# A change to a kernel

A Trainium2 kernel in Tile. Each change is traced through the code before it is run; then its result is given, and at the end why.

## The inputs

From the reference program:

~~~python
D_MODEL = 1024
BATCH = 1
SEQ = 512
DEPTH = 2
GRID_W = 64
CTX_LEN = 256
N_MIXERS = 2
FF_HIDDEN = 2816
RW_HEAD = 64
RW_HEADS = D_MODEL // RW_HEAD
DECAY_LORA = 64
AAA_LORA = 64
GATE_LORA = 160
HY_N_FILT = 2
HY_BANDS = 16
HY_EMB = 2 * HY_BANDS + 1
HY_HID = 64
HY_FAST_DECAY = 0.3
HY_SLOW_DECAY = 1.5
HY_TARGET = 1e-2
NORM_EPS = 1e-6
GN_EPS = 64e-5
N_RWKV = (DEPTH + N_MIXERS - 1) // N_MIXERS
N_HYENA = DEPTH // N_MIXERS
kernel_name = 'hybrid_rwkv7_hyena_diffusion_block'
F32 = jnp.float32
_first_inputs = setup_inputs
~~~

The reference program's inputs, by name, type and shape:

~~~text
x: float32 [1, 512, 1024]
c: float32 [1, 1024]
ctx: float32 [1, 256, 1024]
c_ctx: float32 [1024]
mod_w: float32 [2, 1024, 9216]
mod_b: float32 [2, 9216]
norm_g: float32 [2, 3, 1024]
ffn_w_gu: float32 [2, 2, 1024, 5632]
ffn_w_down: float32 [2, 2, 2816, 1024]
rw_mix: float32 [1, 6, 1024]
rw_w_rkv: float32 [1, 3, 1024, 1024]
rw_w_o: float32 [1, 1024, 1024]
rw_w0: float32 [1, 2, 1024]
rw_w1: float32 [1, 2, 1024, 64]
rw_w2: float32 [1, 2, 64, 1024]
rw_a0: float32 [1, 2, 1024]
rw_a1: float32 [1, 2, 1024, 64]
rw_a2: float32 [1, 2, 64, 1024]
rw_g1: float32 [1, 1024, 160]
rw_g2: float32 [1, 160, 1024]
rw_k_k: float32 [1, 1024]
rw_k_a: float32 [1, 1024]
rw_r_k: float32 [1, 16, 64]
rw_ln_g: float32 [1, 1024]
rw_ln_b: float32 [1, 1024]
hy_w_in: float32 [1, 1024, 3072]
hy_conv_w: float32 [1, 3, 3072]
hy_conv_b: float32 [1, 3072]
hy_f_w1: float32 [1, 33, 64]
hy_f_b1: float32 [1, 64]
hy_f_freq: float32 [1, 2, 64]
hy_f_w2: float32 [1, 64, 64]
hy_f_b2: float32 [1, 64]
hy_f_w3: float32 [1, 64, 2048]
hy_deltas: float32 [1, 2, 1024]
hy_bias: float32 [1, 2, 1024]
hy_w_out: float32 [1, 1024, 1024]
final_g: float32 [1024]
~~~

## The kernel

This version passes the check below. Parts that the changes do not touch are left out, as marked.

~~~python
import math
from contextlib import ExitStack
import numpy as np
import concourse.bass as bass
import concourse.tile as tile
from concourse import mybir
F32 = mybir.dt.float32
F32R = mybir.dt.float32r
I32 = mybir.dt.int32
AF = mybir.ActivationFunctionType
ALU = mybir.AluOpType
AX = mybir.AxisListType
PSUM = bass.MemoryType.PSUM
DRAM = bass.MemoryType.DRAM
P = 128
D = 1024
DT = D // P
F = 2816
FT = F // P
TL = 512
TC = 256
# ... lines 22 to 30 stand in the diff
MXP = 2
MK = {ET.DVE, ET.Activation}
MKN = (2, 2, 2, 2, 0, 3, 3, 2)
MKO = 5
KW = 5
PQ = 3
# ... lines 37 to 49 stand in the diff
HALVES = [(0, TL // 2, "l"), (TL // 2, TL // 2, "l")]
_PV = (
    ["c", "cctx"]
    + [f"modb{i}{k}" for i in range(2) for k in range(9)]
    + [f"ng{i}{s}" for i in range(2) for s in range(3)]
    + ["fg"]
# ... lines 56 to 85 left out
def shape_constants():
    r = np.arange(P)
    parts = {}
    parts["ident"] = np.eye(P)
    parts["bo64"] = (r[:, None] // 64 == r[None] // 64) / 64.0
    sel = np.zeros((P, DT, 16))
    for m in range(DT):
        sel[r, m, 2 * m + r // 64] = 1.0
    parts["sel16"] = sel.reshape(P, P)
    s = r % 64
    t = np.arange(64)
    parts["tri"] = np.stack(
        [s[:, None] < t, s[:, None] <= t, s[:, None] > t, s[:, None] >= t], 1
    ).reshape(P, 2 * P)
# ... lines 100 to 105 stand in the diff
    o = 0
    for n, a in parts.items():
        CST[n] = (o, a.shape[1])
        o += a.shape[1]
    CST["all"] = (0, o)
    cst = np.concatenate([a.astype(np.float32) for a in parts.values()], axis=1)
    selT = np.zeros((48, DT, P), np.float32)
# ... lines 113 to 133 left out
def host_arrays(I):
    I = {k: np.asarray(v) for k, v in I.items()}
    A = {}
    A["xT"] = I["x"][0].T
    A["ctxT"] = I["ctx"][0].T
    v = pv_vectors(I)
    A["pv"] = np.concatenate([v[n].reshape(DT, P).T for n in _PV], axis=1)
    A["mod_w"] = I["mod_w"]
    A["wgu"] = I["ffn_w_gu"].reshape(4, D, 2 * F)
# ... lines 143 to 148 stand in the diff
    A["wa2"] = np.concatenate([wa2, wa2], axis=1)
    A["g1"] = I["rw_g1"][0]
    A["g2"] = I["rw_g2"][0]
    A["win"] = I["hy_w_in"][0]
    A["wout"] = I["hy_w_out"][0]
    A["fw1"] = I["hy_f_w1"][0]
    A["fw2"] = I["hy_f_w2"][0]
    A["fw3"] = I["hy_f_w3"][0]
    A["fsm"] = np.stack(
        [I["hy_f_b1"][0], I["hy_f_freq"][0, 0], I["hy_f_b2"][0], I["hy_f_freq"][0, 1]], axis=1
# ... lines 159 to 164 stand in the diff
        assert a.dtype == np.float32
    return A
class Norm:
    def __init__(self, K, X, i, s, segs):
        self.K, self.X, self.i, self.s, self.segs = K, X, i, s, segs
        self.acc, self.y, self.pb = ([None] * len(segs) for _ in range(3))
    def tile(self, tag, shape, h, bufs=1):
        return self.K.gnp.tile(shape, F32, tag=f"{tag}{h}", name=self.K.nm(tag), bufs=bufs)
    def sq(self, h, m):
        nc = self.K.nc
        o, w, _ = self.segs[h]
        src = self.X[m][:, o : o + w]
# ... lines 177 to 188 left out
        pt = self.K.sps(nt)
# ... lines 190 to 195 left out
    def bcast(self, h):
# ... lines 197 to 200 left out
        pt = self.K.sps(w)
# ... lines 202 to 205 left out
        self.pb[h] = self.tile("nacc", [P, w], h)[:, :w]
        nc.scalar.copy(self.pb[h], pt)
    def scaled(self, h, m, dst, gain):
        o, w, _ = self.segs[h]
# ... lines 210 to 213 left out
    def parts(self, pool, h, m, hi, lo):
        nc = self.K.nc
        o, w, _ = self.segs[h]
        gain, shift = self.mod(h)
        t = pool.tile([P, 512], F32, tag="nx", name=self.K.nm("nx"))[:, :w]
        self.scaled(h, m, t, gain)
        nc.scalar.activation(hi[:, o : o + w], t, AF.Identity, bias=shift[:, m : m + 1])
        nc.vector.scalar_tensor_tensor(
            lo[:, o : o + w], t, shift[:, m : m + 1], hi[:, o : o + w].bitcast(F32), ALU.add, ALU.subtract
        )
    def shifted(self, h, m, t):
        gain, shift = (v[:, m : m + 1] for v in self.mod(h))
        self.K.nc.scalar.activation(t, t, AF.Identity, scale=gain, bias=shift)
class K:
    def __init__(self, tc, A, ctx):
        self.tc, self.nc, self.A, self.ctx = tc, tc.nc, A, ctx
        self.cp = self.pool("const", 1)
        self.psp = None
        self.rawp = None
        self.splp = None
        self.dram = ctx.enter_context(tc.tile_pool(name="scratch", bufs=1, space=DRAM))
        self.bg = []
        self.uid = 0
    def pool(self, name, bufs, ctx=None):
        return (ctx or self.ctx).enter_context(self.tc.tile_pool(name=name, bufs=bufs))
    def psum(self, cx, bufs=8):
        self.psp = cx.enter_context(self.tc.tile_pool(name="psum", bufs=bufs, space=PSUM))
        self.sps = self.ps
    def raw_pool(self, cx, raw=2):
# ... lines 243 to 245 left out
    def split_pool(self, cx, bufs=3, raw=2):
        self.raw_pool(cx, raw)
        self.splp = self.pool("spl", bufs, cx)
    def nm(self, s):
        self.uid += 1
        return f"{s}_{self.uid}"
    def ps(self, w=512):
        return self.psp.tile([P, 512], F32, tag="ps", name=self.nm("ps"))[:, :w]
    def const(self, name, shape, dt=F32):
        return self.cp.tile(shape, dt, tag=name, name=name)
    def consts(self):
        nc, A = self.nc, self.A
        self.pvt = self.const("pv", [P, NPV])
# ... lines 259 to 266 left out
        self.cs = self.const("cs", [P, DT, 2])
        for j, n in enumerate(("c", "cctx")):
            nc.scalar.activation(self.cs[:, :, j], self.pv(n), AF.Silu)
    def c(self, n):
        o, w = CST[n]
        return self.cst[:, o : o + w]
    def pv(self, n):
        return self.pvt[:, PVI[n] : PVI[n] + DT]
# ... lines 275 to 292 left out
    def gate(self, who, i, s):
        return self.der_slot(who, i, s, 1)
# ... lines 295 to 300 left out
        raw = self.modp.tile([P, D], F32, tag="mraw", name=self.nm("mraw"), bufs=self.nmod)
# ... lines 302 to 314 left out
        row = self.modp.tile([2, D], F32, tag="mrow", name=self.nm("mrow"))
        for n in range(2):
            nc.scalar.copy(row[:, n * 512 : (n + 1) * 512], acc[n][:2, :])
        pt = self.ps(2 * DT)
# ... lines 319 to 349 left out
        for _ in range(n):
# ... lines 351 to 359 left out
    def plan(self, loads):
        self.wplan = list(loads)
        self.wq = []
        self.wfetch(self.nraw - 1)
    def wfetch(self, n):
        while self.wplan and len(self.wq) < n:
            src, k, cols, rows = self.wplan.pop(0)
            raw = self.rawp.tile([P, 2048], F32, tag="raw", name=self.nm("raw"))[:rows, : k * cols]
            raw = raw.rearrange("p (a c) -> p a c", a=k)
            self.nc.sync.dma_start(raw, src.rearrange("(a p) c -> p a c", p=rows))
            self.wq.append((raw, k, cols, rows))
    def wload(self):
        raw, n, cols, rows = self.wq.pop(0)
# ... lines 373 to 387 left out
        nc.tensor.matmul(out, wh, xh, start=start, stop=False)
        nc.tensor.matmul(out, wh, xl, start=False, stop=False)
        nc.tensor.matmul(out, wl, xh, start=False, stop=stop)
    def split(self, hi, lo, src, pool=False):
        self.nc.scalar.copy(hi, src)
        (self.nc.gpsimd if pool else self.nc.vector).tensor_tensor(lo, src, hi.bitcast(F32), ALU.subtract)
    def rsqrt(self, pool, v, shape, bufs=None, tags=("rsy", "rst")):
        nc = self.nc
        y = pool.tile(shape, F32, tag=tags[0], name=self.nm("rsy"), bufs=bufs)
        t = pool.tile(shape, F32, tag=tags[1], name=self.nm("rst"), bufs=bufs)
        self.rsqrt_into(y, t, v)
        return y
    def rsqrt_into(self, y, t, v):
        nc = self.nc
        nc.vector.tensor_scalar(y.bitcast(I32), v.bitcast(I32), 1, None, ALU.logical_shift_right)
        nc.vector.tensor_scalar(y.bitcast(I32), y.bitcast(I32), -1, 0x5F3759DF, ALU.mult, ALU.add)
        for _ in range(3):
# ... lines 405 to 411 stand in the diff
            wh, wl = W[m // 2]
            c = slice((m % 2) * P, (m % 2 + 1) * P)
            pt = self.ps(w)
            for k in range(n):
                self.mm3(pt, wh[k][:, c], wl[k][:, c], xh[k][:, o : o + w], xl[k][:, o : o + w], k == 0, k == n - 1)
            post(m, pt, o, w, h)
            nxt.sq(h, m)
        W[0] = self.wload()
# ... lines 420 to 432 stand in the diff
                nxt.stat(0)
            elif p == 1:
                nxt.bcast(0)
    def head(self, pool, tp, nrm, W):
        hh, hl = ([pool.tile([P, W], F32R, tag=f"{n}{m}", name=self.nm(n)) for m in range(DT)] for n in ("hh", "hl"))
        done = set()
        def parts(h):
            if h < len(nrm.segs) and h not in done:
                done.add(h)
                nrm.stat(h)
                nrm.bcast(h)
                for m in range(DT):
                    nrm.parts(tp, h, m, hh[m], hl[m])
        def prods(ws, seg, hs):
            o0, w0, _ = seg
            pts = [self.ps(w0) for _ in ws]
            for h in hs:
                parts(h)
                o, w, _ = nrm.segs[h]
# ... lines 452 to 463 left out
    def ffn(self, X, segs, i, s, f, parts, nrm, nxt, first=None):
        nc, tc = self.nc, self.tc
        W = sum(w for _, w, _ in segs)
        with ExitStack() as cx:
# ... lines 468 to 475 left out
            tp = self.pool("fft", 2, cx)
# ... lines 477 to 488 left out
            def post(m, pt, o, w, h):
                nc.vector.scalar_tensor_tensor(
                    X[m][:, o : o + w], pt, gates[nxt.segs[h][2]][:, m : m + 1], X[m][:, o : o + w], ALU.mult, ALU.add
                )
# ... lines 493 to 499 left out
            for n in parts:
                dh, dl = [], []
                for jp in range(j0, j0 + n, 2):
# ... lines 503 to 507 left out
                    cs = [slice(jj * P, (jj + 1) * P) for jj in range(2)]
# ... lines 509 to 531 left out
                for mp in range(0, DT, 2):
                    wh, wl = self.wload()
                    for m in (mp, mp + 1):
                        c = slice((m % 2) * P, (m % 2 + 1) * P)
                        for o, w, who in segs:
# ... lines 537 to 540 left out
                            nc.vector.scalar_tensor_tensor(
                                X[m][:, o : o + w], pt, gates[who][:, m : m + 1], X[m][:, o : o + w], ALU.mult, ALU.add
                            )
                    self.bg_step(2)
    def scratch(self, name, shape):
        return self.dram.tile(shape, F32, tag=name, name=name)
# ... lines 547 to 556 stand in the diff
        nm = lambda n, x: n + "".join(map(str, x))
        self.S_A = {x: self.scratch(nm("S_A", x), [6, P, NP, 2, 64]) for x in gd}
        self.S_K = {x: self.scratch(nm("S_K", x), [6, P, NP, 2, 64]) for x in gd}
    def head_rows(self, pool, tag, ri, n, nt, pad):
        nc = self.nc
        out = pool.tile([48, nt * P], F32R, tag=tag, name=self.nm(tag), bufs=1)
        pad = pad[:, : nt * 48].rearrange("p (a c) -> p a c", a=nt)
        nc.gpsimd.memset(pad, 0.0)
        for o in (0, 32):
            nc.scalar.copy(pad[:, :, o : o + n], ri)
        for j0 in range(0, nt, 4):
            k = min(4, nt - j0)
            pt = self.ps(k * P)
            for j in range(k):
                nc.tensor.transpose(pt[:48, j * P : (j + 1) * P], pad[:, j0 + j, :], self.ident)
            c = slice(j0 * P, (j0 + k) * P)
            nc.scalar.copy(out[:, c], pt[:48])
            nc.vector.tensor_sub(out[32:48, c], pt[32:48], out[32:48, c].bitcast(F32))
        return out
    def rwkv_proj(self, X, nrm, xclose):
        nc = self.nc
        A = self.A
        for m in range(DT):
            nc.sync.dma_start(self.S_x[m], X[m][:, :TL])
        with ExitStack() as cx:
            self.psq = cx.enter_context(self.tc.tile_pool(name="psq", bufs=PQ, space=PSUM))
# ... lines 583 to 586 left out
            raw = self.rawp.tile([P, 2048], F32, tag="raw", name=self.nm("raw"))[:48, :D]
# ... lines 588 to 637 left out
                    a = xp.tile([P, TA], F32R, tag="xh", name=self.nm("xh"))[:, :W]
                    b = xp.tile([P, TA], F32R, tag="xl", name=self.nm("xl"))[:, :W]
# ... lines 640 to 663 left out
            def first(wh, wl, ccs):
# ... lines 665 to 667 left out
                for q, (o, w, _) in enumerate(both):
# ... lines 669 to 674 left out
                    lo = lambda m: nc.vector.tensor_tensor(
# ... lines 676 to 802 left out
                a = xp.tile([P, TA], F32R, tag="xh", name=self.nm("gh"))[:rows, :TL]
                b = xp.tile([P, TA], F32R, tag="xl", name=self.nm("gl"))[:rows, :TL]
# ... lines 805 to 819 left out
    def rwkv_prep(self, bp):
        nc = self.nc
        cE = 0.5 * math.exp(-0.5)
        W = TA // 2
# ... lines 824 to 826 left out
        def ps(w):
            return self.psq.tile([P, 512], F32, tag="pq", name=self.nm("pq"))[:, :w]
        def T(tag, w=W, bufs=2):
            return bp.tile([P, W], F32, tag=tag, name=self.nm(tag), bufs=bufs)[:, :w]
# ... lines 831 to 874 left out
        def middle(s):
# ... lines 876 to 881 left out
            for d in range(2):
# ... lines 883 to 908 left out
                for hh in range(2):
                    h_ = slice(hh * 64, hh * 64 + 64)
# ... lines 911 to 937 left out
        for i in range(n + 2):
            gens = []
            if 0 <= i - 2:
                gens.append(back(items[i - 2]))
            if 0 <= i - 1 < n:
                gens.append(middle(items[i - 1]))
            if i < n:
                gens.append(front(items[i]))
# ... lines 946 to 959 stand in the diff
        def flat(ap):
            n = len(ap.shape)
            if n == 3:
# ... lines 963 to 981 stand in the diff
            KK = T([P, 2, NP, 2, 64], "KK", 2)
            for hh in range(2):
                nc.gpsimd.memset(AG[hr[1 - hh], :, hh], 0.0)
                nc.sync.dma_start(
                    AG[hr[hh], :, hh].rearrange("p c a s t -> p c (a s t)"),
                    self.S_A[x][c, hr[hh]].rearrange("c p a s t -> p c (a s t)"),
                )
# ... lines 989 to 1029 stand in the diff
            Hu = T([P, NP, 64], "Hu", RKT) if ns == 2 else None
            sc = self.psc.tile([P, NP, 2, 2, 64], F32, tag="sc", name=self.nm("sc"))
            for p_ in range(NP):
                nc.tensor.matmul(
# ... lines 1034 to 1043 stand in the diff
                    ALU.mult,
                )
                if ns == 2:
                    nc.scalar.copy(Hu[h_], sc[h_, :, hh, 1, :])
                    if hh == 1:
                        nc.gpsimd.tensor_tensor(
                            Hu, Hu, tri[:, d, 1].unsqueeze(1).to_broadcast([P, NP, 64]), ALU.mult
# ... lines 1051 to 1053 left out
        def lanes(t):
            Bcc = t["Bc"].rearrange("p c a t -> p (c a) t")
            lin = self.dram.tile([64, 1024], F32, tag=f"lin{t['i'] % 2}", name=self.nm("lin"))
            for hb in range(4):
                nc.sync.dma_start(
                    bass.AP(lin.tensor, lin.offset + hb * 16384, [(32, 32), (1024, 16), (1, 32)]),
                    Bcc[hb * 32 : hb * 32 + 32, :, (hb % 2) * 32 : (hb % 2) * 32 + 32],
                )
            t["lin"] = lin
        def lanes2(t):
            lin = t["lin"]
            L = T([P, 32, 32], "L", 2)
            nc.sync.dma_start(flat(L), bass.AP(lin.tensor, lin.offset, [(0, 2), (1024, 64), (1, 1024)]))
            Dl = T([P, 16, 32], "Dl", 2)
            nc.scalar.copy(flat(Dl), self.c("id32"))
            t["L"] = (L, Dl)
        def invert(t):
# ... lines 1071 to 1128 left out
        def off1(t):
            lrs, hrs, lc, hc = halves(t["d"])
            XTc = t["XT"].rearrange("p c a t -> p (c a) t")
            Bcc = t["Bc"].rearrange("p c a t -> p (c a) t")
            Dlo = T([P, 16, 32], "Dlo", 1)
            NX = Dlo
            px = self.ps().rearrange("p (a t) -> p a t", a=16)
            for hh in range(2):
                nc.vector.transpose(Dlo[lrs[hh]], XTc[lrs[hh], :, lc])
            for cp in range(16):
                for hh in range(2):
                    nc.tensor.matmul(px[hrs[hh], cp], Bcc[lrs[hh], cp, hc], Dlo[lrs[hh], cp], start=True, stop=True)
            for hh in range(2):
                nc.scalar.copy(NX[hrs[hh]], px[hrs[hh]])
            t["NX"] = NX
        def off2(t):
            lrs, hrs, lc, hc = halves(t["d"])
            XTc = t["XT"].rearrange("p c a t -> p (c a) t")
            NX = t["NX"]
            px = self.ps().rearrange("p (a t) -> p a t", a=16)
            for cp in range(16):
                for hh in range(2):
# ... lines 1151 to 1282 stand in the diff
                    return
        def drain(gen):
            for _ in gen:
# ... lines 1286 to 1293 stand in the diff
            if x is not None:
                count[0] += 1
                while count[1] < 2 * N and 2 * count[1] < count[0] + LDA:
# ... lines 1297 to 1429 stand in the diff
            self.rwkv_scratch()
            mp = self.midp = self.pool("mid", 1, cx)
            self.rk32 = mp.tile([P, DT], F32, tag="rk32", name="rk32")
            nc.vector.tensor_scalar(self.rk32, self.pv("r_k"), 32.0, None, ALU.mult)
            self.omka = mp.tile([P, DT], F32, tag="omka", name="omka")
            nc.vector.tensor_scalar(self.omka, self.pv("k_a"), -0.5, 1.0, ALU.mult, ALU.add)
            self.hka = mp.tile([P, DT], F32, tag="hka", name="hka")
# ... lines 1437 to 1441 left out
            for d in range(2):
                nc.vector.tensor_scalar(self.hw0[:, d], self.pv(f"w0{d}"), 0.5, None, ALU.mult)
                nc.vector.tensor_scalar(self.ha0[:, d], self.pv(f"a0{d}"), 0.5, None, ALU.mult)
            self.PC = mp.tile([P, DT, 2, NC], F32, tag="PC", name="PC")
            with ExitStack() as c2:
                mp = self.midp = self.pool("mid2", 1, c2)
                self.midw, self.mida = (
                    [mp.tile([P, TA], F32R, tag=f"{n}{d}", name=f"{n}{d}") for d in range(2)] for n in ("mw", "ma")
# ... lines 1450 to 1464 stand in the diff
        A = self.A
        TWO_PI = 2 * math.pi
        c1 = float(np.float32(6.28125))
        c2 = float(np.float32(np.float32((TWO_PI - c1) * 2**20).astype(np.int32) * 2.0**-20))
        c3 = float(np.float32(TWO_PI - c1 - c2))
        MAGIC = 1.5 * 2**23
        LIM = float(np.nextafter(np.float32(math.pi), np.float32(0)))
        def load(n, shape):
            t = sp.tile(shape, F32, tag=n, name=n)
            nc.sync.dma_start(t, A[n])
            return t
# ... lines 1476 to 1492 left out
        pt = ps()
# ... lines 1494 to 1496 left out
        pt = ps()
# ... lines 1498 to 1500 left out
        wp = mkwp()
        for n in range(2):
            for hf in range(2):
# ... lines 1504 to 1518 left out
                for q in range(2):
                    G = wp.tile([P, 6, 512], F32, tag="G", name=self.nm("G"))
# ... lines 1521 to 1550 left out
        raw = self.rawp.tile([P, 2048], F32, tag="raw", name=self.nm("raw"))[:, : n * cols].rearrange("p (a c) -> p a c", a=n)
# ... lines 1552 to 1556 left out
    def hyena(self, X, nrm, xclose, newX):
        nc = self.nc
        A = self.A
# ... lines 1560 to 1567 left out
        with ExitStack() as cx:
# ... lines 1569 to 1642 left out
            def spectra(n, hf, vt, Z):
                for q in range(2):
                    G = gp.tile([P, 6 - 2 * q, 512], F32, tag=f"G{q}", name=self.nm("G"))
# ... lines 1646 to 1694 left out
            def conv(n, hf):
                Z = {}
# ... lines 1697 to 1720 left out
            def post(m, pt, o, w, h):
                nc.vector.scalar_tensor_tensor(
                    X[m][:, o : o + w], pt, self.gate("l", 1, 1)[:, m : m + 1], X[m][:, o : o + w], ALU.mult, ALU.add
                )
# ... lines 1725 to 1742 left out
def build(tc, A, out):
    with ExitStack() as ctx:
# ... lines 1745 to 1748 left out
        xp = xs.enter_context(tc.tile_pool(name="x0", bufs=1, side="right"))
        X = [xp.tile([P, TA], F32, tag=f"x{m}", name=f"x0{m}") for m in range(DT)]
        box = {"st": xs}
        def open_norm():
            k.gnp = box["st"].enter_context(tc.tile_pool(name="norm", bufs=1, side="right"))
        k.open_norm = open_norm
        open_norm()
        k.nmod = 8
        both = ("l", "c")
        lat = ("l",)
        n0 = Norm(k, X, 0, 0, [LAT, CTX])
        n1 = Norm(k, X, 0, 1, [LAT, CTX])
# ... lines 1761 to 1789 left out
        X, nrm = k.rwkv(X, n1, xs.close, lambda: open_x("x1"))
        k.bg_mods([(1, j, lat) for j in range(5)])
        nxt = Norm(k, X, 1, 0, HALVES)
        k.ffn(X, [LAT], 0, 2, 1, [8, 6, 8], nrm, nxt)
        k.bg_mods([(1, j, lat) for j in range(5, 9)])
        nrm, nxt = nxt, Norm(k, X, 1, 1, HALVES)
        k.ffn(X, [LAT], 1, 0, 2, [8, 6, 8], nrm, nxt)
        X, nrm = k.hyena(X, nxt, box["st"].close, lambda: open_x("x2"))
        nxt = Norm(k, X, None, None, HALVES)
# ... lines 1799 to 1813 left out
~~~

## The check

Each version is built for the chip and then run in the instruction-level simulator with its race detector on. The run must end, and the outputs must be finite and agree with the reference within bounds. A version can fail by a data race, a semaphore race, a deadlock, NaN or inf, wrong values, a read of memory that it has not written, or a refusal by the build. The simulator fills memory that was never written with NaN and refuses most reads of bytes that still belong to an earlier tile. Tile gives a tile its slot at its first write; tiles of one tag take their slots in the order in which the code first writes them, while other ready work may be reordered; a deadlock over slots is found when the kernel is built.

## Change 1, to the kernel above

~~~diff
--- before.py
+++ after.py
@@ -22,9 +22,11 @@
 TA = TL + TC
 NP = 4
 RING = 10
-RKT = 17
-LA = 12
-LDA = 2
+RKT = 18
+LA = 11
+LDA = 1
+SVB = 1
+KLB = 2
 ET = mybir.EngineType
 MS = {ET.PE, ET.DVE}
 NPREP = 1.0
@@ -37,13 +39,12 @@
 WPOOL = True
 PB = 2
 BF16 = mybir.dt.bfloat16
-NBG = 4
+NBG = 2
 ZB = 12
 HFS = 2
 HSK = 3
-NI = ((5, 5, 7, 0), (4, 4, 4, 5))
-PBUF = 2
-PSK = 3
+NI = ((3, 3, 3), (3, 3, 3), (3, 3, 3), (3, 2, 2))
+IO, UQ, O1, O2 = 6, 3, 1, 0
 NC = TA // 64
 LAT = (0, TL, "l")
 CTX = (TL, TC, "c")
@@ -100,6 +101,7 @@
     sc = np.ones((P, 6, 65))
     sc[:, :, 0] = 0.0
     parts["scan"] = sc.reshape(P, 390)
+    parts["rows"] = r[:, None] // 32 == np.arange(4)
     parts["sgn"] = (1.0 - 2.0 * (r % 2)).reshape(P, 1)
     j = 2 * np.arange(16)[None, :, None] + (r // 64)[:, None, None]
     parts["id32"] = (np.arange(32)[None, None, :] == j).reshape(P, 512)
@@ -143,6 +145,7 @@
     A["wd"] = I["ffn_w_down"].reshape(4, F, D)
     A["wrkv"] = I["rw_w_rkv"][0]
     A["wo"] = I["rw_w_o"][0]
+    A["lng"] = I["rw_ln_g"]
     A["w1"] = np.concatenate([I["rw_w1"][0, 0], I["rw_w1"][0, 1]], axis=1)
     A["a1"] = np.concatenate([I["rw_a1"][0, 0], I["rw_a1"][0, 1]], axis=1)
     wa2 = np.concatenate([I["rw_w2"][0], I["rw_a2"][0]]).reshape(4, 64, DT, P).transpose(2, 1, 0, 3)
@@ -159,6 +162,7 @@
     )
     A["delt"] = I["hy_deltas"][0].reshape(1, 2 * D)
     A["cst"], A["selT"] = shape_constants()
+    A["selq"] = np.concatenate([A["selT"][4 * q : 4 * q + 32, q * 256 : q * 256 + 256] for q in range(4)])
     A["zT"], A["negt"], A["fdt"], A["idf"] = hyena_constants()
     A = {k: np.ascontiguousarray(a) for k, a in A.items()}
     for a in A.values():
@@ -405,7 +409,7 @@
             nc.vector.tensor_tensor(t, y, y, ALU.mult)
             nc.vector.scalar_tensor_tensor(t, t, -0.5, v, ALU.mult, ALU.mult)
             nc.vector.scalar_tensor_tensor(y, t, 1.5, y, ALU.add, ALU.mult)
-    def tail(self, n, xh, xl, post, nxt, later=None):
+    def tail(self, n, xh, xl, post, nxt, later=None, keep=False):
         W = {}
         def mul(m, h):
             o, w, _ = nxt.segs[h]
@@ -420,13 +424,13 @@
         if later:
             later()
         for m in range(2):
-            for h in range(2):
+            for h in range(1 if keep else 2):
                 mul(m, h)
         for p in (1, 2, 3):
             W[p] = self.wload()
             for m in (2 * p, 2 * p + 1):
                 mul(m, 0)
-        for p in (3, 1, 2):
+        for p in (3, 0, 1, 2) if keep else (3, 1, 2):
             for m in (2 * p, 2 * p + 1):
                 mul(m, 1)
             if p == 3:
@@ -547,10 +551,7 @@
     def rwkv_scratch(self):
         self.S_k = [self.scratch(f"S_k{m}", [P, TA]) for m in range(DT)]
         self.S_r = [self.scratch(f"S_r{m}", [P, TL]) for m in range(DT)]
-        self.S_v = [self.scratch(f"S_v{m}", [P, TL]) for m in range(DT)]
-        self.S_b = [self.scratch(f"S_b{m}", [P, TL]) for m in range(DT)]
-        self.S_g = [self.scratch(f"S_g{m}", [P, TL]) for m in range(DT)]
-        self.S_y = [self.scratch(f"S_y{m}", [P, TL]) for m in range(DT)]
+        self.S_v, self.S_b, self.S_g = (self.scratch(f"S_{n}", [DT, P, TL]) for n in "vbg")
         self.S_x = [self.scratch(f"S_x{m}", [P, TL]) for m in range(DT)]
         self.S_V = [self.scratch(f"S_V{g}", [NC, 2, 64, NP, 64]) for g in range(2)]
         gd = [(g, d, h) for g in range(2) for d in range(2) for h in range(2)]
@@ -946,14 +947,17 @@
             while gens:
                 gens = [x for x in gens if next(x, 0) is None]
                 yield
-    def rwkv_scan(self, cx):
+    def rwkv_scan(self, cx, po):
         nc = self.nc
         pp = self.pool("schk", 1, cx)
         hr = [slice(0, 64), slice(64, P)]
-        selT = pp.tile([48, NP * P], F32R, tag="selT", name="selTs")
-        raw = pp.tile([P, NP, TL], F32, tag="ysum", name=self.nm("raw"))[:48, 0]
-        nc.sync.dma_start(raw, self.A["selT"][:, : NP * P])
-        nc.scalar.copy(selT, raw)
+        ysum = po.tile([P, DT, TL], F32, tag="ysum", name="ysum")
+        selg = po.tile([P, 256], F32, tag="selg", name="selg")
+        nc.sync.dma_start(selg, self.A["selq"])
+        lng = ysum[:, 0, :256]
+        for q in range(4):
+            nc.sync.dma_start(lng[q * 32 : q * 32 + 32], self.A["lng"][:, q * 256 : q * 256 + 256].to_broadcast([32, 256]))
+        nc.gpsimd.tensor_tensor(selg, selg, lng, ALU.mult)
         tri = self.c("tri").rearrange("p (d s t) -> p d s t", d=2, s=2)
         def T(shape, tag, bufs=1):
             return pp.tile(shape, F32, tag=tag, name=self.nm(tag), bufs=bufs)
@@ -963,19 +967,17 @@
                 return ap.rearrange("p a b -> p (a b)")
             return ap.rearrange("p a b c -> p (a b c)")
         blocks = []
-        for g in range(2):
-            for b in range(3):
-                for d in range(2):
-                    bo = ([8, 0, 4] if d == 0 else [8, 4, 0])[b]
-                    chs = [bo + j for j in (range(4) if d == 0 else range(3, -1, -1))]
-                    blocks.append(dict(i=len(blocks), g=g, d=d, b=b, chs=chs))
-        pairs = [(t, j) for t in blocks for j in range(2)]
-        lines = [[(t, ci) for t in blocks if t["d"] == d for ci in range(4)] for d in range(2)]
+        for b in range(6):
+            for d in range(2):
+                o = (8, 10, 0, 2, 4, 6)[b] if d == 0 else (10, 8, 6, 4, 2, 0)[b]
+                blocks.append(dict(i=len(blocks), d=d, b=b, chs=[o, o + 1] if d == 0 else [o + 1, o]))
+        pairs = [(t, g) for t in blocks for g in range(2)]
+        lines = [[(t, ci) for t in blocks if t["d"] == d for ci in range(2)] for d in range(2)]
+        M = len(lines[0])
         def load(i):
-            t, j = pairs[i]
-            g, d = t["g"], t["d"]
-            ch = min(t["chs"][2 * j : 2 * j + 2])
-            ns = 2 if ch < 8 else 1
+            t, g = pairs[i]
+            d = t["d"]
+            ch = min(t["chs"])
             x = (g, d, ch // 6)
             c = slice(ch % 6, ch % 6 + 2)
             AG = T([P, 2, 2, NP, 2, 64], "AG", RING)
@@ -989,41 +991,41 @@
             nc.sync.dma_start(
                 KK.rearrange("p c a s t -> p c (a s t)"), self.S_K[x][c].rearrange("c p a s t -> p c (a s t)")
             )
-            t.setdefault("ld", {})[j] = (ch, AG, KK)
-        def load_v(t, ci):
-            v = t.setdefault("v", {})[ci] = T([P, 2, NP, 64], f"SV{t['d']}", 2)
+            t.setdefault("ld", {})[g] = (ch, AG, KK)
+        def load_v(t, g, ci):
+            v = t.setdefault("v", {})[g, ci] = T([P, 2, NP, 64], f"SV{t['d']}{g}", SVB)
             for hh in range(2):
                 nc.sync.dma_start(
                     v[hr[1 - hh], hh].rearrange("p a v -> p (a v)"),
-                    self.S_V[t["g"]][t["chs"][ci], hh].rearrange("s a v -> s (a v)"),
+                    self.S_V[g][t["chs"][ci], hh].rearrange("s a v -> s (a v)"),
                 )
-        def load_k(t, ci):
+        def load_k(t, g, ci):
             ch = t["chs"][ci]
-            k = t.setdefault("k", {})[ci] = T([P, NP, 2, 64], f"KL{t['d']}", 2)
+            k = t.setdefault("k", {})[g, ci] = T([P, NP, 2, 64], "KL", KLB)
             nc.sync.dma_start(
                 k.rearrange("p a s t -> p (a s t)"),
-                self.S_K[t["g"], t["d"], ch // 6][ch % 6].rearrange("p a s t -> p (a s t)"),
+                self.S_K[g, t["d"], ch // 6][ch % 6].rearrange("p a s t -> p (a s t)"),
             )
-        def keys(t, ci):
-            k = t["k"][ci]
+        def keys(t, g, ci):
+            k = t["k"][g, ci]
             kt = self.ps()
             for p_ in range(NP):
                 nc.tensor.transpose(kt[:, p_ * P : (p_ + 1) * P], k[:, p_].rearrange("p s t -> p (s t)"), self.ident)
-            KT = t.setdefault("KT", {})[ci] = T([P, NP, 2, 64], f"KT{t['d']}", 2)
+            KT = t.setdefault("KT", {})[g, ci] = T([P, NP, 2, 64], "KT", 2)
             nc.scalar.copy(flat(KT), kt)
         ev = []
         def evacs(n):
             for _ in range(n):
                 if ev:
                     ev.pop(0)()
-        def stage_a(t, ci):
+        def stage_a(t, g, ci):
             d = t["d"]
             ch = t["chs"][ci]
-            j = ci // 2
-            ch0, AG, KK = t["ld"][j]
+            ch0, AG, KK = t["ld"][g]
             c = ch - ch0
+            u = 2 * g + ci
             ns = 2 if ch < 8 else 1
-            if ci == 0:
+            if u == 0:
                 t["Bc"] = T([P, 4, NP, 64], "Bc", 3)
                 t["ops"] = {}
             Bc = t["Bc"]
@@ -1034,10 +1036,10 @@
                     sc[:, p_, :, :ns, :], KK[:, c, p_].rearrange("p s t -> p (s t)"), AG[:, c, :, p_, :ns, :],
                     start=True, stop=True,
                 )
-            t["ops"][ci] = (AG[:, c], Hu)
+            t["ops"][g, ci] = (AG[:, c], Hu)
             def evac(hh):
                 h_, o_ = hr[hh], hr[1 - hh]
-                nc.scalar.copy(Bc[h_, ci], sc[h_, :, hh, 0, :])
+                nc.scalar.copy(Bc[h_, u], sc[h_, :, hh, 0, :])
                 nc.scalar.copy(AG[o_, c, hh, :, :ns], sc[o_, :, hh, :ns, :])
                 nc.gpsimd.tensor_tensor(
                     AG[o_, c, hh, :, :ns], AG[o_, c, hh, :, :ns], tri[o_, d, :ns].unsqueeze(1).to_broadcast([64, NP, ns, 64]),
@@ -1151,132 +1153,129 @@
                     nc.tensor.matmul(px[lrs[hh], cp], NX[hrs[hh], cp], XTc[hrs[hh], cp, hc], start=True, stop=True)
             for hh in range(2):
                 nc.scalar.activation(XTc[lrs[hh], :, hc], px[lrs[hh]], AF.Copy, scale=-1.0)
-        st = {}
-        pss = [self.psp.tile([P, 512], F32, tag=f"pss{d}", name=f"pss{d}", bufs=1) for d in range(2)]
-        psy = [self.psp.tile([P, 256], F32, tag=f"psy{d}", name=f"psy{d}", bufs=1) for d in range(2)]
-        def carry(t, ci):
-            g, d, ch = t["g"], t["d"], t["chs"][ci]
-            SV = t["v"][ci]
+        S = {}
+        pss, psy = ([self.psp.tile([P, 2, NP, 64], F32, tag=f"{n}{d}", name=f"{n}{d}", bufs=1) for d in range(2)] for n in ("pss", "psy"))
+        def carry(t, g, ci):
+            d, ch = t["d"], t["chs"][ci]
+            SV = t["v"][g, ci]
             if t["b"] == 0 and ci == 0:
-                st["S", d] = None
+                S[d, g] = None
                 for hh in range(2):
                     nc.gpsimd.memset(SV[hr[hh], hh], 0.0)
                 return
-            Sn, pch = st["S", d]
+            Sn, pch = S[d, g]
             pci = pch if d == 0 else ch
             pc = self.PC[:, g * NP : (g + 1) * NP, d, pci : pci + 1]
             for hh in range(2):
                 nc.vector.tensor_mul(SV[hr[hh], hh], Sn[hr[hh]], pc[hr[hh]].to_broadcast([64, NP, 64]))
             nc.gpsimd.tensor_tensor(Sn, Sn, pc.to_broadcast([P, NP, 64]), ALU.mult)
-        def rhs(t, ci):
-            SV, (AG, Hu) = t["v"][ci], t["ops"][ci]
-            rp = pss[t["d"]][:, :256].rearrange("p (a v) -> p a v", a=NP)
+        def rhs(t, g, ci):
+            SV, (AG, Hu) = t["v"][g, ci], t["ops"][g, ci]
+            rp = pss[t["d"]][:, g]
             for p_ in range(NP):
                 for hh in range(2):
                     nc.tensor.matmul(rp[hr[hh], p_], AG[:, hh, p_, 0], SV[:, hh, p_], start=True, stop=True)
             R = t["R"] = T([P, NP, 64], f"RHS{t['d']}", 1)
             nc.scalar.copy(R, rp)
             if t["chs"][ci] < 8:
-                yp = t["yp"] = psy[t["d"]].rearrange("p (a t) -> p a t", a=NP)
+                yp = psy[t["d"]][:, g]
                 for p_ in range(NP):
                     for hh in range(2):
-                        nc.tensor.matmul(yp[hr[hh], p_], SV[:, hh, p_], AG[:, hh, p_, 1], start=p_ == 0, stop=False)
-        def solve(t, ci):
-            SV, R = t["v"][ci], t["R"]
-            up = pss[t["d"]][:, :256].rearrange("p (a v) -> p a v", a=NP)
+                        nc.tensor.matmul(yp[hr[hh], p_], SV[:, hh, p_], AG[:, hh, p_, 1], start=g == 0 and p_ == 0, stop=False)
+        def solve(t, g, ci):
+            SV, R = t["v"][g, ci], t["R"]
+            up = pss[t["d"]][:, g]
             for p_ in range(NP):
                 for hh in range(2):
-                    nc.tensor.matmul(up[hr[hh], p_], t["XT"][hr[hh], ci, p_], R[hr[hh], p_], start=True, stop=True)
+                    nc.tensor.matmul(up[hr[hh], p_], t["XT"][hr[hh], 2 * g + ci, p_], R[hr[hh], p_], start=True, stop=True)
             for hh in range(2):
                 nc.scalar.activation(SV[hr[hh], hh], up[hr[hh]], AF.Copy, scale=-1.0)
-        def advance(t, ci):
+        def advance(t, g, ci):
             d, ch = t["d"], t["chs"][ci]
-            UV, (AG, Hu), KT = t["v"][ci], t["ops"][ci], t["KT"][ci]
-            sp = pss[t["d"]][:, :256].rearrange("p (a v) -> p a v", a=NP)
+            UV, (AG, Hu), KT = t["v"][g, ci], t["ops"][g, ci], t["KT"][g, ci]
+            sp = pss[d][:, g]
             for p_ in range(NP):
                 for hh in range(2):
                     nc.tensor.matmul(sp[hr[hh], p_], KT[:, p_, hh], UV[:, hh, p_], start=True, stop=True)
-            if st["S", d] is None:
-                Sn = T([P, NP, 64], f"Sn{d}", 1)
+            if S[d, g] is None:
+                Sn = T([P, NP, 64], f"Sn{d}{g}", 1)
                 nc.vector.tensor_copy(Sn, sp)
             else:
-                Sn = st["S", d][0]
+                Sn = S[d, g][0]
                 nc.vector.tensor_add(Sn, sp, Sn)
-            st["S", d] = (Sn, ch)
+            S[d, g] = (Sn, ch)
             if ch < 8:
-                yp = t["yp"]
+                yp = psy[d][:, g]
                 for p_ in range(NP):
                     for hh in range(2):
                         h_ = hr[hh]
-                        nc.tensor.matmul(yp[h_, p_], UV[h_, hh, p_], Hu[h_, p_], start=False, stop=p_ == NP - 1)
-                if t["b"] == 1 and d == 0 and ci == 0:
-                    st["y"] = T([P, NP, TL], "ysum", 1)
-                ys = st["y"][:, :, ch * 64 : ch * 64 + 64]
-                if (ch <= 4) == (d == 0):
-                    nc.scalar.copy(ys, yp)
-                else:
-                    nc.vector.tensor_add(ys, ys, yp)
-        def skew(gens, every=1):
-            live = []
-            gens = list(gens)
-            n = 0
-            while gens or live:
-                if gens and n % every == 0:
-                    live.append(gens.pop(0))
-                n += 1
-                live = [x for x in live if next(x, 0) is None]
+                        nc.tensor.matmul(yp[h_, p_], UV[h_, hh, p_], Hu[h_, p_], start=False, stop=g == 1 and p_ == NP - 1)
+                if g == 1:
+                    ys, yp = ysum[:, :, ch * 64 : ch * 64 + 64], psy[d].rearrange("p g a t -> p (g a) t")
+                    if (ch <= 4) == (d == 0):
+                        nc.scalar.copy(ys, yp)
+                    else:
+                        nc.vector.tensor_add(ys, ys, yp)
+        bo64 = self.c("bo64")
+        sel = self.c("sel16")
+        def post(chs, wp):
+            cs = [slice(ch * 64, ch * 64 + 64) for ch in chs]
+            n = len(chs)
+            ys = [ysum[:, :, c] for c in cs]
+            w = lambda tag, shape=[P, DT, 64], bufs=1: wp.tile(shape, F32, tag=tag, name=self.nm(tag), bufs=bufs)
+            def loads(c):
+                v, bn, gt = w("pv"), w("psq", bufs=2), w("pg")
+                for dst, src in ((v, self.S_v), (bn, self.S_b), (gt, self.S_g)):
+                    nc.sync.dma_start(dst, src[:, :, c].rearrange("m p t -> p m t"))
+                nc.gpsimd.tensor_tensor(v, v, bn, ALU.mult)
+                nc.gpsimd.tensor_tensor(v, v, self.pv("ln_b").unsqueeze(2).to_broadcast([P, DT, 64]), ALU.add)
+                return v, gt
+            first = loads(cs[0])
+            sqs = []
+            for j, y in enumerate(ys):
+                pt = self.ps()
+                nc.tensor.matmul(pt, bo64, y, start=True, stop=True)
                 yield
-        def post(g, ysum):
-            W = TL // 2
-            vp = pss[1][:, 256:288].rearrange("p (j c) -> p j c", j=4)
-            bo64 = self.c("bo64")
-            sel = self.c("sel16").rearrange("p (m c) -> p m c", c=16)
-            w3 = lambda tag: T([P, W], tag, PBUF)
-            def centre(m):
+                nc.vector.tensor_sub(y, y, pt.rearrange("p (m t) -> p m t", m=DT))
+                sqs.append(w("psq", bufs=2))
+                nc.scalar.activation(sqs[j], y, AF.Square)
+                yield
+            vp = self.ps(n * 64)
+            for j, sq in enumerate(sqs):
+                for q in range(4):
+                    for i in range(2):
+                        nc.tensor.matmul(
+                            vp[q * 32 : q * 32 + 32, j * 64 : j * 64 + 64], sel[:, 16 * i : 16 * i + 32], sq[:, 2 * q + i],
+                            start=i == 0, stop=i == 1,
+                        )
+            yield
+            v, ri, t = (w(x, [P, P])[:, : n * 64] for x in ("pvv", "pvy", "pvt"))
+            nc.vector.tensor_scalar(v, vp, 1.0 / 64, 64e-5, ALU.mult, ALU.add)
+            self.rsqrt_into(ri, t, v)
+            yield
+            for j, y in enumerate(ys):
+                v, gt = first if j == 0 else loads(cs[j])
+                rq = w("prq", [P, 4, 64])
+                nc.gpsimd.tensor_tensor(
+                    rq, ri[:, j * 64 : j * 64 + 64].unsqueeze(1).to_broadcast([P, 4, 64]),
+                    self.c("rows").unsqueeze(2).to_broadcast([P, 4, 64]), ALU.mult,
+                )
+                yield
                 pt = self.ps()
-                nc.tensor.matmul(pt, bo64, ysum[:, m], start=True, stop=True)
+                for i in range(2):
+                    nc.tensor.matmul(
+                        pt[:, i * 256 : i * 256 + 256], selg[:, i * P : (i + 1) * P], rq.rearrange("p q t -> p (q t)"),
+                        start=True, stop=True,
+                    )
                 yield
-                nc.vector.tensor_sub(ysum[:, m], ysum[:, m], pt)
-                yield
-                sqs = [w3("py"), w3("pv")]
-                for hf in range(2):
-                    nc.scalar.activation(sqs[hf], ysum[:, m, hf * W : (hf + 1) * W], AF.Square)
-                yield
-                for hf in range(2):
-                    for j in range(2):
-                        nc.tensor.matmul(
-                            vp[:, hf * 2 + j, 2 * m : 2 * m + 2], sqs[hf][:, j * P : (j + 1) * P], sel[:, 0, :2],
-                            start=True, stop=True,
-                        )
-                yield
-            yield from skew([centre(m) for m in range(NP)])
-            v = T([P, 32], "pvv", 1)
-            nc.vector.tensor_scalar(v, vp.rearrange("p j c -> p (j c)"), 1.0 / 64, 64e-5, ALU.mult, ALU.add)
-            ri = self.rsqrt(pp, v, [P, 32], bufs=1, tags=("pvy", "pvt")).rearrange("p (j c) -> p j c", j=4)
-            ri = self.head_rows(pp, "pvr", ri, 8, 4, T([P, 192], "pvp"))
-            yield
-            def finish(m, hf):
-                mg = g * NP + m
-                mc = slice(mg, mg + 1)
-                c = slice(hf * W, (hf + 1) * W)
-                y, v, gt, bn = (w3("p" + n) for n in "yvgb")
-                for dst, src in ((v, self.S_v), (gt, self.S_g), (bn, self.S_b)):
-                    nc.sync.dma_start(dst, src[mg][:, c])
-                yield
-                nc.gpsimd.tensor_tensor(v, v, bn, ALU.mult)
-                pt = self.ps(W)
-                nc.tensor.matmul(pt, selT[:, m * P : (m + 1) * P], ri[:, c], start=True, stop=True)
-                yield
-                nc.vector.tensor_mul(y, ysum[:, m, c], pt)
-                yield
-                nc.scalar.activation(y, y, AF.Identity, bias=self.pv("ln_b")[:, mc], scale=self.pv("ln_g")[:, mc])
+                pt = pt.rearrange("p (i q t) -> p q i t", i=2, q=4)
+                y4 = y.rearrange("p (q i) t -> p q i t", i=2)
+                nc.vector.tensor_mul(y4, y4, pt)
                 yield
                 nc.vector.tensor_add(y, y, v)
                 yield
                 nc.vector.tensor_mul(y, y, gt)
-                nc.sync.dma_start(self.S_y[mg][:, c], y)
                 yield
-            yield from skew([finish(m, hf) for m in range(NP) for hf in range(2)], PSK)
         def step(gen, n):
             for _ in range(n):
                 if next(gen, 0) == 0:
@@ -1286,8 +1285,7 @@
                 pass
         N = len(blocks)
         none = iter(())
-        nxt = iter([(t, ci) for t in blocks for ci in range(4)])
-        ld = iter(range(2 * N))
+        nxt = iter([(t, g, ci) for t in blocks for g in range(2) for ci in range(2)])
         count = [0, 0]
         def scores():
             x = next(nxt, None)
@@ -1297,133 +1295,94 @@
                     load(count[1])
                     count[1] += 1
                 stage_a(*x)
-        inv = [none]
-        def inverse(t):
-            lanes(t)
-            lanes2(t)
-            t["inv"] = invert(t)
-        def istep(n):
-            step(inv[0], n)
         def uninverse(t):
             drain(t["inv"])
             unlane(t)
             unlane2(t)
+        def item(n, ahead=0):
+            k, c = divmod(n, 4)
+            d, g = divmod(c, 2)
+            pos = k - d + ahead
+            return (lines[d][pos][0], g, lines[d][pos][1]) if 0 <= pos < M and n >= 0 else None
         load(0)
-        load(1)
-        count[1] = 2
-        for t, ci in lines[0][:2] + lines[1][:2]:
-            load_v(t, ci)
-            load_k(t, ci)
-        for n in range(4):
-            scores()
-            evacs(2)
-        inverse(blocks[0])
-        inv[0] = blocks[0]["inv"]
-        for n in range(LA - 4):
-            scores()
-            evacs(2)
-            istep(8)
-            if n == 3:
-                inverse(blocks[1])
-            if n == 4:
-                uninverse(blocks[0])
-                inv[0] = blocks[1]["inv"]
-        inverse(blocks[2])
-        off1(blocks[0])
-        off2(blocks[0])
+        count[1] = 1
+        for d in range(2):
+            for g in range(2):
+                x = (lines[d][0][0], g, lines[d][0][1])
+                load_v(*x)
+                carry(*x)
+        ready = {39: (4, 5), 43: (3, 6), 47: (2, 7), 49: (1,)}
         bg = none
-        carry(*lines[0][0])
-        keys(*lines[0][0])
-        load_k(*lines[0][2])
-        M = len(lines[0])
-        at = lambda d, n: lines[d][n] if 0 <= n < M else None
-        for k in range(M + 3):
-            a, b, pb = at(0, k), at(1, k - 2), at(1, k - 3)
-            ev_k = k % 2 == 0
-            bq = lambda q: blocks[q] if q < N else None
-            offq = None if ev_k else bq((k + 1) // 2)
-            unq = bq((k + 2) // 2) if ev_k else None
-            newq = bq((k + LA // 2 - 1) // 2) if (k + LA // 2 - 1) % 2 == 0 else None
-            n1, n2, n3, n4 = NI[k % 2]
-            cur = bq((k + 2) // 2 if ev_k else (k + 3) // 2)
-            inv[0] = cur["inv"] if cur else none
-            if a:
-                rhs(*a)
-            istep(n1)
-            if pb:
-                advance(*pb)
-                if at(1, k - 1):
-                    load_v(*at(1, k - 1))
-            if b:
-                carry(*b)
-            if pb and pb[0]["b"] == 2 and pb[1] == 3:
-                bg = post(pb[0]["g"], st["y"])
-            step(bg, NBG)
-            if a:
-                solve(*a)
-            istep(n2)
+        block = lambda n: blocks[n // 4] if 0 <= n // 4 < N else None
+        for n in range(-LA, 4 * M + 5):
+            p, x = item(n - 1), item(n)
+            inv = block(n + IO)
+            ni = NI[(n + IO) % 4] if inv else (0, 0, 0)
+            inv = inv["inv"] if inv else none
+            if n in ready:
+                drain(bg)
+                bg = post(ready[n], po)
+            if p:
+                solve(*p)
+            step(inv, ni[0])
+            if x:
+                rhs(*x)
             step(bg, NBG)
             scores()
-            if b:
-                keys(*b)
-                if at(1, k):
-                    load_k(*at(1, k))
+            step(inv, ni[1])
             evacs(1)
-            if b:
-                rhs(*b)
-            if offq:
-                off1(offq)
+            if (n + O1) % 4 == 0 and block(n + O1):
+                off1(block(n + O1))
+            if (n + O2) % 4 == 0 and block(n + O2):
+                off2(block(n + O2))
             evacs(1)
-            istep(n3)
-            if unq:
-                uninverse(unq)
             step(bg, NBG)
-            if a:
-                if a[0]["b"] == 1 and a[1] == 0:
-                    drain(bg)
-                advance(*a)
-                if at(0, k + 2):
-                    load_v(*at(0, k + 2))
-            if at(0, k + 1):
-                carry(*at(0, k + 1))
-            if offq:
-                off2(offq)
-            if b:
-                solve(*b)
-            istep(n4)
+            if p:
+                advance(*p)
+            step(inv, ni[2])
+            y = item(n - 1, 1)
+            if p and y:
+                load_v(*y)
+                carry(*y)
+            if x:
+                keys(*x)
+            if item(n + KLB - 1):
+                load_k(*item(n + KLB - 1))
             step(bg, NBG)
-            scores()
-            if at(0, k + 1):
-                keys(*at(0, k + 1))
-                if at(0, k + 3):
-                    load_k(*at(0, k + 3))
-            evacs(2)
-            if newq:
-                inverse(newq)
+            if (n + IO) % 4 == UQ and block(n + IO):
+                uninverse(block(n + IO))
+            if (n + LA + 1) % 4 == 0 and block(n + LA):
+                t = block(n + LA)
+                lanes(t)
+                lanes2(t)
+                t["inv"] = invert(t)
         drain(bg)
-    def out_proj(self, X, i, w, nxt):
+        return ysum, lambda wp: post((0,), wp)
+    def rwkv_out(self, X, w, nxt, ysum, post):
         nc = self.nc
         with ExitStack() as cx:
             self.psum(cx)
-            self.split_pool(cx, 6)
+            self.split_pool(cx, 8)
             yp = self.pool("oy", 1, cx)
-            tp = self.pool("ot", 2, cx)
-            self.plan([(w[:, mp * P : (mp + 2) * P], DT, 2 * P, P) for mp in range(0, DT, 2)])
-            yh, yl = [], []
+            wp = self.pool("op", 1, cx)
+            self.plan((w[:, mp * P : (mp + 2) * P], DT, 2 * P, P) for mp in range(0, DT, 2))
+            yh, yl = ([yp.tile([P, TL], F32R, tag=f"y{n}{m}", name=f"y{n}{m}") for m in range(DT)] for n in "hl")
+            def parts(h):
+                o, w, _ = nxt.segs[h]
+                c = slice(o, o + w)
+                for m in range(DT):
+                    self.split(yh[m][:, c], yl[m][:, c], ysum[:, m, c])
+            parts(0)
+            for _ in post(wp):
+                pass
+            parts(1)
             for m in range(DT):
                 nc.sync.dma_start(X[m], self.S_x[m])
-                t = tp.tile([P, TL], F32, tag="yt", name=self.nm("yt"))
-                nc.sync.dma_start(t, self.S_y[m])
-                a = yp.tile([P, TL], F32R, tag=f"yh{m}", name=self.nm("yh"))
-                b = yp.tile([P, TL], F32R, tag=f"yl{m}", name=self.nm("yl"))
-                self.split(a, b, t)
-                yh.append(a)
-                yl.append(b)
-            def post(m, pt, o, w, h):
+            def post(m, pt, o, w, h=None):
                 nc.vector.scalar_tensor_tensor(
-                    X[m][:, o : o + w], pt, self.gate("l", i, 1)[:, m : m + 1], X[m][:, o : o + w], ALU.mult, ALU.add
+                    X[m][:, o : o + w], pt, self.gate("l", 0, 1)[:, m : m + 1], X[m][:, o : o + w], ALU.mult, ALU.add
                 )
-            self.tail(DT, yh, yl, post, nxt)
+            self.tail(DT, yh, yl, post, nxt, keep=True)
     def rwkv(self, X, nrm, xclose, newX):
         nc = self.nc
         with ExitStack() as cx:
@@ -1450,15 +1409,16 @@
                 )
                 self.selT = mp.tile([48, D], F32R, tag="selT", name="selT")
                 self.rwkv_proj(X, nrm, xclose)
+            po = self.pool("post", 1, cx)
             with ExitStack() as c2:
                 self.psc = c2.enter_context(self.tc.tile_pool(name="pscore", bufs=1, space=PSUM))
                 self.psum(c2, 2)
                 with self.tc.manual_schedule(engines=MS):
-                    self.rwkv_scan(c2)
-        X = newX()
-        self.open_norm()
-        nxt = Norm(self, X, 0, 2, HALVES)
-        self.out_proj(X, 0, self.A["wo"], nxt)
+                    ysum, post = self.rwkv_scan(c2, po)
+            X = newX()
+            self.open_norm()
+            nxt = Norm(self, X, 0, 2, HALVES[::-1])
+            self.rwkv_out(X, self.A["wo"], nxt, ysum, post)
         return X, nxt
     def hyena_filters(self, fd, sp, mkwp, ps):
         nc = self.nc
~~~

### Trace

1. The hunks in order.
- Constants: `RKT` 17→18, `LA` 12→11, `LDA` 2→1, new `SVB=1` and `KLB=2`, `NBG` 4→2, new `NI` and `IO,UQ,O1,O2 = 6,3,1,0`; `PBUF` and `PSK` go.
- Host: `parts["rows"]` (128×4), `A["lng"]`, `A["selq"]` (128×256).
- `tail`: `keep` delays half 1 of W[0].
- Scratch: `S_v, S_b, S_g` become single [8,128,512] tiles; `S_y` goes.
- Scan head: `ysum` (16 KiB) and `selg` in `po`.
- Blocks: 12 blocks of two chunks, each covering both g.
- Tags: `SV{d}{g}`, `KL`, `KT`, `Sn{d}{g}`; `psy` widens to [2,NP,64].
- `post` is rewritten per chunk; the main loop becomes one item per trip; `out_proj` becomes `rwkv_out`, inside `cx`.

2. Host arrays. `selq` block q takes rows 4q..4q+31 and columns 256q..256q+255. `selT` has 48 rows, and q=3 takes 12..43, which is inside. Could the second copy at rows 32..47, which the o=32 half of `head_rows` matches, leak in? For q=3 it would bring rows 32..43, heads 0..11, while the columns belong to heads 12..15, so those entries are zero. Its fill lines are left out; with the head layout of `head_rows`, row 32q+k has a one where k = 2i + r//64. `rows` is boolean but is cast by `astype(np.float32)`.

3. Variance. `sel[:, 16*i : 16*i + 32]`: for i=0 the ones sit at k=0,1 and also 18,19 (m=1's block); for i=1 at k=2,3 and 20,21. Row 32q+k thus holds head 4q+k for k<4. Rows 18..21 hold finite sums and the others zero, so `v` is at least 64e-5 and the rsqrt is finite. All 128 partitions of `vp` are written: four column tiles at 0, 32, 64, 96, each pair completed before the next start. The next start in that quadrant clears bits, not data, by the Trainium skill's page on PSUM.

4. Spread. `rq[p,q,t] = ri[p,t]·(p//32==q)`; the matmul with `selg[:, i*P:(i+1)*P]` gives ri of head 4q+2i+r//64, which is 2m+r//64 for m=2q+i. The view `"p (i q t) -> p q i t"` against `"p (q i) t"` pairs the same m. `lng` places ln_g[256q+i·128+r] on rows 32q..32q+31, so the gain is right. The sum is y·g·rstd + (v·bn + ln_b), times gate: the old formula reordered. The multiply has one PSUM input; the GpSimd operands are all in SBUF.

5. Item schedule. n=4k+2d+g, pos=k−d, M=12. n=0: d0 g0 pos 0. n=2,3: pos −1, None. n=6: d1 g0 pos 0. The last item is n=51 (d1 g1 pos 11); its solve and advance fall at n=52, the last trip of `range(-LA, 4*M+5)`. Nothing is dropped.

6. Are scores ready? Stage s runs at n=s−11 and both its evacs pop in the same trip. Block i's four stages end at n=4i−8, and `(n+LA+1)%4==0` gives n=4i−8 with `block(n+LA)`=i, after the evacs. Inversion steps run at n=4i−6..4i−3, `uninverse` at 4i−3, `off1` at 4i−1, `off2` at 4i. The first solve of block i is at n=4i+1 (d0) or 4i+3 (d1). For negative n, `n // 4` is −1, so `block` gives None.

7. Rings.
- `Hu`: taken as a strict ring, stage s would reuse the slot of stage s−18. For d1, g=0, ci=1 the tile is s'=4i+1, last read in advance at n=4i+7; reuse comes at n=s'+7=4i+8. It fits by one trip. For g=1, ci=1 the figures are 4i+8 against 4i+10.
- `AG`: pair q is loaded at s=2q−1 and reused by q+10 at n=4i+2g+8; its last read is rhs at 4i+6+g.
- `KK`: q+2 is loaded at s=2q+3, after stages 2q and 2q+1.
- `Bc`: live from 4i−11 to 4i−1; block i+3 starts at 4i+1, so three suffice.
- `L`, `Dl`: allocated at 4i−8, done by 4i−3; i+2 asks at 4i.
- `XT`'s depth is in left-out lines. Its life is 4i−3..4i+8, with i+1 at 4i+1, i+2 at 4i+5, i+3 at 4i+9: three live. Before, unlane at k=2q−2 and use to 2q+3 also gave three.

8. Loads. With `LDA=1`, at s=1 the test is 2<3, so pair 1 loads before s=2; at s=45 it is 46<47, so pair 23 loads. `load_k(item(n+1))` at n=−1 fetches item 0, and `keys` at n=0 reads it. `KT` is written at n and read by advance at n+1, two live at most.

9. Can `SVB=1` close a cycle? `load_v(*y)` for the next position of (d,g) comes after `advance(*p)`, the last reader. `carry` then fills the other halves from `S[d,g]`, set by that advance. `t["R"]` is read by `solve(*p)` before `rhs(*x)` rewrites it. Each closes in program order.

10. PSUM accumulation in `psy[d]`. At n=4k `start=g == 0 and p_ == 0` clears the bank's bits in both halves. At 4k+1 g=1 writes columns 256.. with clear bits, so it overwrites; advance g=0 then adds to set bits. At 4k+2 advance g=1 adds and both g are read. The next start is at 4k+4. `pss` products are all start and stop, with nothing left to accumulate. Banks: `sc` 2, `ps` 2, `pss` 2, `psy` 2, total 8.

11. `ysum` order. d0 finishes chunk ch at n=18+4ch, d1 at 52−4ch. ch=4: 34 against 36, d0 copies. ch=5: 38 against 32, d1 copies. The test `(ch <= 4) == (d == 0)` matches. Completion: 4→36, 5→38, 3→40, 6→42, 2→44, 7→46, 1→48, 0→52. `ready` at 39, 43, 47, 49 follows each; chunk 0 is left to `rwkv_out`.

12. Could `post` starve `ps`? With two yields per step and two chunks, a `pt` stays live only between the first and second step of n=40 (and 44). Each of `off2` and the score code takes at most one `ps` tile whose evacuation is written before the next. The body of `invert` is left out; if its steps hold one tile each, one slot is enough. The single-chunk `post` holds `pt` from the end of n=49 to n=50, where rhs uses `pss`. `psq`: bn, sq0, sq1; sq1 takes bn's slot after the GpSimd multiply, and the second chunk's bn follows the variance matmuls. No cycle.

13. `rwkv_out`. The inner `def post` rebinds the parameter only after `for _ in post(wp)`. `HALVES[::-1]` makes half 0 columns 256..511, chunks 4..7, ready; `parts(1)` follows chunk 0. `keep=True` needs four weight pairs at once; `split_pool(cx, 8)` rises from 6, when three were needed. The stats of half 0 at p==3 come after all its products. `po` remains open, since `rwkv_out` is inside `cx`.

14. Space in the scan. Removed: selT 2, ysum 8, post tiles 8, pvr 2, pvp 0.75, small 0.4, KL 4, KT 4 = about 29 KiB. Added: Hu 1, Sn 2, po 16+1+2+4+2+1.5+1 = 27.5, about 30.5 KiB. Growth is about 1.4 KiB; the full total cannot be formed from the printed lines.

15. No fault was found. Taken as a strict ring, the tightest new access is `Hu` reuse at n=4i+8 after `advance` at 4i+7, covered by `RKT = 18`. The shared `psy` bank is closed by the start only at g==0. What remains is the unseen space total, the unseen `invert` body and the strided 3-D moving operand of the `bo64` product. The forecast is that the version passes.

Verdict before the run: it passes the check (chance of passing: 80 in 100).

### Result

The version passed the check.

## Why change 1 passed

A near version failed with a data race:

~~~text
PsumBankConflict: PSUM bank conflict (core 0): PE WRITE(ps_1836_13126) and the earlier PE WRITE(ps_1836_13126) both use PSUM bank 6, partitions 0-31, and nothing orders them: the earlier instruction is PE instruction #6985 and engine PE is only synchronized with PE instructions through #6960. PSUM collision: two Tensor Engine matmuls from different row tiles (stationary operands at SBUF partitions 0 and 32, tiling mode 32x128) write the same PSUM bank quadrant (partitions 0-127 and 0-127) without ordering. The PE array runs different row tiles of one tiling mode concurrently; on trn2 this is NRT error 1004 (PSUM_COLLISION) at 4 or more fp32 columns per matmul and silently wrong sums at 1-2 c [cut]
~~~

From that version to this one:

~~~diff
--- before.py
+++ after.py
@@ -102,4 +102,5 @@
     sc[:, :, 0] = 0.0
     parts["scan"] = sc.reshape(P, 390)
+    parts["rows"] = r[:, None] // 32 == np.arange(4)
     parts["sgn"] = (1.0 - 2.0 * (r % 2)).reshape(P, 1)
     j = 2 * np.arange(16)[None, :, None] + (r // 64)[:, None, None]
@@ -1255,15 +1256,20 @@
             for j, y in enumerate(ys):
                 v, gt = first if j == 0 else loads(cs[j])
+                rq = w("prq", [P, 4, 64])
+                nc.gpsimd.tensor_tensor(
+                    rq, ri[:, j * 64 : j * 64 + 64].unsqueeze(1).to_broadcast([P, 4, 64]),
+                    self.c("rows").unsqueeze(2).to_broadcast([P, 4, 64]), ALU.mult,
+                )
+                yield
                 pt = self.ps()
                 for i in range(2):
-                    for q in range(4):
-                        h_ = slice(q * 32, q * 32 + 32)
-                        m = 2 * q + i
-                        nc.tensor.matmul(
-                            pt[:, m * 64 : m * 64 + 64], selg[h_, i * P : (i + 1) * P], ri[h_, j * 64 : j * 64 + 64],
-                            start=True, stop=True,
-                        )
+                    nc.tensor.matmul(
+                        pt[:, i * 256 : i * 256 + 256], selg[:, i * P : (i + 1) * P], rq.rearrange("p q t -> p (q t)"),
+                        start=True, stop=True,
+                    )
                 yield
-                nc.vector.tensor_mul(y, y, pt.rearrange("p (m t) -> p m t", m=DT))
+                pt = pt.rearrange("p (i q t) -> p q i t", i=2, q=4)
+                y4 = y.rearrange("p (q i) t -> p q i t", i=2)
+                nc.vector.tensor_mul(y4, y4, pt)
                 yield
                 nc.vector.tensor_add(y, y, v)
~~~

The easiest place to break is the spread of the reciprocal roots in `post`. Eight outputs must land in one PSUM bank, while their stationary data sits in four 32-partition groups. The near version cut the contraction: `selg[h_, i * P : (i + 1) * P]` with `h_` of 32 rows, each product writing all 128 partitions of the same `pt`. Its message names stationary operands at partitions 0 and 32, mode 32x128, one bank and no ordering. The pair is likely q=0 and q=1 of one `i`.

The rule stands in the message and in the Trainium skill's PSUM page. Different row tiles of one tiling mode run concurrently and may not write one bank quadrant together. Queue order does not separate them. At 64 columns per product, above the limit of 4 in the message, that is error 1004 on the chip.

This version contracts over all 128 rows. `rq` is `ri` times `self.c("rows")`, zero outside group q in column block q. `selg[:, i * P : (i + 1) * P]` then gives two products of 256 columns, both from the same full row tile. The view `"p (i q t) -> p q i t"` restores the order m=2q+i.

The 64-row products in `solve` and `advance` write `hr[hh]` from row tile `hr[hh]`, so different row tiles meet different quadrants. The variance products use all 128 rows and differ only in column tile.

The trace in hindsight. The forecast was right. Step 4 proves the algebra of the spread but never asks which row tiles write `pt`, the point the near version failed on; step 3 notes only column tiles.

False steps. Step 6: "For negative n, `n // 4` is −1" holds only for −4 to −1; −11 gives −3, and the range test still returns None. Step 12: "only between the first and second step of n=40 (and 44)" leaves out n=48. The loop calls `step(bg, NBG)` three times, which is six yields per trip. The first spread `pt` of the generators made at n=39, 43 and 47 is therefore left open at yield 8, in the first step of n=40, 44 and 48, and is read in the second step.

Steps 2, 6, 7, 12 and 13 rested partly on left-out lines. The pass settles the space total and the slots.

To carry over. When a small product is packed into one PSUM bank, list the stationary start partition and row count of each matmul beside its output quadrants: different row tiles of one tiling mode must not share a bank quadrant unordered, whatever the columns.
